# A change to a kernel

A Trainium2 kernel in raw Bass. Each change is traced through the code before it is run; then its result is given, and at the end why.

## The inputs

From the reference program:

~~~python
D_MODEL = 1024
BATCH = 1
SEQ = 512
DEPTH = 2
DEC_BATCH = 8
DEC_SEQ = 1
PAST_LEN = 256
PAGE_SIZE = 128
HEAD_DIM = 64
N_HEADS_A = D_MODEL // HEAD_DIM
N_HEADS_B = D_MODEL // HEAD_DIM
N_KV_B = N_HEADS_B // 4
DILATED = ((128, 1), (512, 4), (2048, 16))
N_DIL = len(DILATED)
BLOCK = 128
ROT_DIM = HEAD_DIM // 4
ROPE_THETA = 500000.0
N_GROUPS = 4
EXPERTS_PER_GROUP = 8
N_EXPERTS = N_GROUPS * EXPERTS_PER_GROUP
TOP_K = 2
D_EXPERT = D_MODEL // 4
N_A_LAYERS = DEPTH // 2
N_B_LAYERS = DEPTH - N_A_LAYERS
SB_BIAS_MIN = 2.0
SB_BIAS_MAX = 8.0
RMS_EPS = 1e-6
NEG_INF = -1e30
kernel_name = "yoco_stickbreak_dilated_hmoe_step"
~~~

The reference program's inputs, by name, type and shape:

~~~text
x_prompt: float32 [1, 512, 1024]
x_sample: float32 [8, 1, 1024]
cache_kv_a: float32 [1, 20, 128, 2, 16, 64]
cache_kv_b1: float32 [8, 128, 2, 4, 64]
cache_kv_b2: float32 [8, 256, 2, 4, 64]
cache_kv_b3: float32 [8, 256, 2, 4, 64]
page_table: int32 [8, 2]
g_attn: float32 [2, 1024]
g_ffn: float32 [2, 1024]
w_qkv_a: float32 [1, 1024, 3072]
w_o_a: float32 [1, 1024, 1024]
sb_bias: float32 [1, 16]
g_kv: float32 [1024]
w_kv_b: float32 [1024, 1536]
k_norm_b: float32 [3, 64]
w_q_b: float32 [1, 1024, 3072]
q_norm_b: float32 [1, 3, 64]
w_o_b: float32 [1, 1024, 1024]
w_router_group: float32 [2, 1024, 4]
b_router_group: float32 [2, 4]
w_router_expert: float32 [2, 1024, 32]
b_router_expert: float32 [2, 32]
w_gate: float32 [2, 32, 1024, 256]
w_up: float32 [2, 32, 1024, 256]
w_down: float32 [2, 32, 256, 1024]
~~~

## The kernel

This version passes the check below. Parts that the changes do not touch are left out, as marked.

~~~python
import math
from contextlib import ExitStack, contextmanager
import numpy as np
import concourse.bass as bass
from concourse import mybir
F32 = mybir.dt.float32
I32 = mybir.dt.int32
ALU = mybir.AluOpType
ACT = mybir.ActivationFunctionType
AX_X = mybir.AxisListType.X
ds = bass.ds
D = 1024
SEQ, DEC = 512, 8
TOK = SEQ + DEC
HALF = TOK // 2
# ... lines 16 to 18 left out
HD = 64
# ... lines 20 to 23 left out
SCALE = HD ** -0.5
EPS = 1e-6
NEG = -1e30
# ... lines 27 to 36 left out
CONST = {}
_at = 0
for _name, _width in (("ident", 128), ("tri", 128), ("strict", 128), ("ones", 128),
                      ("cos", NT * 8), ("sin", NT * 8), ("cosr", NT * 8), ("sinr", NT * 8), ("valid", NT), ("iota", NE), ("iota99", NE),
                      ("iota64", CAP), ("gid", 2 * NT), ("sid", 2 * NT), ("below", 128), ("pidx", 1), ("sel8", DEC), ("eps", 1), ("eps64", NT), ("mhalf", NT),
                      ("m0", 4 * 256), ("m1", 128), ("m2", 128)):
    CONST[_name] = (_at, _at + _width)
    _at += _width
NCONST, NFIRST = _at, CONST["m0"][0]
S1ROWS = PAST // 4 + 1 + PAST // 16 + 1 + 1
def constants():
    c = np.zeros((128, NCONST), np.float32)
    def put(name, a):
        lo, hi = CONST[name]
# ... lines 51 to 59 left out
    half = HD // 8
    inv = np.power(np.float32(500000.0), -np.arange(half, dtype=np.float32) * np.float32(2.0) / np.float32(HD // 4))
# ... lines 62 to 68 left out
    put("valid", np.stack([np.arange(128) < rows for _, rows in TILES], 1))
# ... lines 70 to 75 left out
    m0 = np.full((128, 4, 256), NEG, np.float32)
    for b in range(4):
        if b:
            m0[:, b, 0:128] = np.where(m >= p, 0, NEG)
        m0[:, b, 128:256] = np.where(m <= p, 0, NEG)
    put("m0", m0)
# ... lines 82 to 92 left out
        self.sem, self.total, self.n, self.base = sem, 0, 0, 0
# ... lines 94 to 123 left out
def build(nc, a, outs):
# ... lines 125 to 133 left out
    with ExitStack() as ctx:
        def sb(name, shape, dt=F32, to=ctx):
            return to.enter_context(nc.sbuf_tensor(name, shape, dt))
        live, ended = [[]], []
        def sem(name):
            live[-1].append(nc.alloc_semaphore(name=name))
            return live[-1][-1]
        def scoped(stage):
            def run(*args, **kw):
                live.append([])
                stage(*args, **kw)
                ended.append(live.pop())
            return run
        def clear_ended():
            while ended:
                nc.clear_and_free_semaphores(ended.pop())
# ... lines 150 to 156 stand in the diff
            return cst[:, CONST[name][0]:CONST[name][1]]
        ident, ones = C("ident"), C("ones")
        s_act, s_dve, s_pool = sem("act_steps"), sem("dve_steps"), sem("pool_steps")
        act_do, dve_do, pool_do = Steps(s_act), Steps(s_dve), Steps(s_pool)
        s_const, s_cleared = sem("const_in"), sem("y_rows_cleared")
        s_x = [sem(f"x_in{t}") for t in range(NT)]
        gain_rows = sb("gain_rows", [128, 2, D])
        gain_row2, gain_row = gain_rows[:, 0, :], gain_rows[:, 1, :]
        ss, rs = sb("ss", [128, NT]), sb("rs", [128, NT])
        small = sb("small", [128, 2])
        wts, wts_far = sb("wts", [128, 2, NT]), sb("wts_far", [128, 2, NT])
        router = sb("router", [128, KT * (NG + NE) + NG + NE + KT])
        wr = router[:, 0:KT * (NG + NE)].rearrange("p (k n) -> p k n", k=KT)
# ... lines 170 to 172 left out
        def router_of_layer(layer):
            s_r.append(sem(f"router_in{layer}"))
            s_wr.append(sem(f"router_scaled{layer}"))
            s_ahead.append(sem(f"x_turned_ahead{layer}"))
        def load_router(eng, layer):
            eng.dma_start(router[:, :], a["router"][layer]).then_inc(s_r[layer], 16)
        def scale_router(dve, layer):
            dve.wait_ge(s_r[layer], 16)
            nc.vector.tensor_tensor(wr[:, :, :], wr[:, :, :], r_gain.unsqueeze(2).to_broadcast([128, KT, NG + NE]),
                                    ALU.mult).then_inc(s_wr[layer], 1)
        def keep_busy(n, b):
            for _ in range(n):
                nc.tensor.matmul(bank(b), ident, cst[:, 0:512], start=True, stop=True)
# ... lines 186 to 192 left out
        class Norm:
            count = 0
            def __init__(self, gains):
# ... lines 196 to 198 left out
                self.s_ms, self.s_rstd = (nc.alloc_semaphore(name=f"{n}{self.k}") for n in ("meansq_ready", "rstd_ready"))
                self.s_g = nc.alloc_semaphore(name=f"gain_in{self.k}") if gains else None
# ... lines 201 to 219 left out
        class OutProjection:
# ... lines 221 to 233 left out
                if k >= 2:
                    pe.wait_ge(self.s_added, k - 1)
                for m in pairs:
                    last = nc.tensor.matmul(bank(at + n)[0:TILES[t][1], :], oT[:, m, 128 * t:128 * t + TILES[t][1]], self.w[m][:, 512 * n:512 * n + 512],
                                            start=(m == pairs[0]), stop=(m == pairs[-1]))
                last.then_inc(self.s_done, 1)
            def add(self, dve, turn, i, at=6):
                t, n = i // 2, i % 2
                dve.wait_ge(self.s_done, 2 * (NT - 1) * turn + i + 1)
                xh = x[0:TILES[t][1], t, 512 * n:512 * n + 512]
                nc.vector.tensor_tensor(xh, xh, bank(at + n)[0:TILES[t][1], :], ALU.add).then_inc(self.s_added, 1)
            def added(self, t):
# ... lines 246 to 256 stand in the diff
            p, k = n // 6, n % 6
            return (2 * p + k // 2, k % 2) if k < 4 else (2 * p + k - 4, 2)
        def weight_rows(layer, e, k):
            name, t = (("w_gate", KT), ("w_up", KT), ("w_down", 2))[k]
# ... lines 261 to 272 stand in the diff
                load_piece(eng, layer, HOME.index(i), home(i))
        ARENA = 2 * NT * D
        UW = HD + KQ
        WB = ARENA + KT * TOK
        wB = slots[:, WB:WB + NDIL * KT * UW].rearrange("p (g k n) -> p g k n", g=NDIL, k=KT)
        gcol = sb("gcol", [128, 2, KT])
        s_unit = [nc.alloc_semaphore(name=f"b_w_in{g}") for g in range(NDIL)]
        s_gcol = nc.alloc_semaphore(name="b_weight_gains_in")
        def load_unit(sp, j, g):
            sp.dma_start(wB[:, g], a["unit_weights_b"][j, g]).then_inc(s_unit[g], 16)
        def unit_pieces(g):
            lo, hi = WB + g * KT * UW, WB + (g + 1) * KT * UW
            return [last_piece(i) for i in range(lo // PIECE, -(-hi // PIECE))]
        yr = slots[:, 0:ARENA].rearrange("p (k n) -> p k n", n=D)
        y_last, sel_T = flat(oT)[:, 2 * D:3 * D], flat(oT)[:, 3 * D:3 * D + TOK]
        s_back = []
        def rows_of_layer(layer):
            s_back.append([nc.alloc_semaphore(name=f"y_back{t}_{layer}") for t in range(NT)])
# ... lines 291 to 294 left out
        def last_pair(t, rows, b, sig):
# ... lines 296 to 298 left out
            last.then_inc(sig, 1)
        rows_of_layer(0)
        phA = ExitStack()
        live.append([])
        xnT = sb("xnT_a", [128, KT, TOK], to=phA)
        EARLY_B = (ARENA + KT * TOK) // PIECE
        EARLY_A = DEC * NCH * D // PIECE
        vres = slots[:, 0:EARLY_A * PIECE].rearrange("p (u n) -> p u n", u=DEC * NCH)
# ... lines 307 to 313 left out
        work = slots[:, EARLY_A * PIECE:]
# ... lines 315 to 326 left out
        with ExitStack() as ph, nc.Block() as block:
# ... lines 328 to 377 left out
            def _(sp):
# ... lines 379 to 383 left out
                sp.dma_start(cst[:, 0:128], a["const"][:, 0:128]).then_inc(s_ident, 16)
# ... lines 385 to 390 left out
                sp.dma_start(cst[:, 128:NFIRST], a["const"][:, 128:NFIRST]).then_inc(s_const, 16)
# ... lines 392 to 401 left out
                for n in range(NPAIR):
# ... lines 403 to 405 left out
                                sp.wait_ge(s_qr, 1)
                                sp.dma_start(qa_rows, qrow).then_inc(s_qst, 16)
                                sp.wait_ge(s_qst, 16)
                            for b in queries[n]:
                                query(b)
                        if n < LAST:
                            sp.wait_ge(s_proj, 6 * n + 2 * m + 2)
                            load_qkv(m, n + 1)
                    if n == LAST:
                        sp.wait_ge(s_proj, 6 * NPAIR)
                        out_a.load(sp, 1, range(NPAIR // 2))
                    if n == 1:
                        out_a.load(sp, 0, (4, 5, 6))
# ... lines 419 to 425 stand in the diff
                        sp.dma_start(dst_p[:, :, c, 128 * n:128 * n + 128], kv_tok[:, c, 0:4, :]).then_inc(s_kvo, 16)
                        dst_s = a_sample[0, :, 0].rearrange("b c h e -> b c (h e)")
                        sp.dma_start(dst_s[:, c, 128 * n:128 * n + 128], kv_tok[0:DEC, c, 4, :]).then_inc(s_kvo, 16)
                sp.wait_ge(s_scan, 4 * NPAIR)
                norm.load(sp)
                sp.wait_ge(s_zero, 1)
                for r in range(0, 2 * TOK, 128):
                    n = min(128, 2 * TOK - r)
                    sp.dma_start(y_rows[r:r + n, :], gain_row2[0:n, :]).then_inc(s_cleared, 16)
# ... lines 435 to 441 stand in the diff
                def turn_in(t):
                    rows = TILES[t][1]
                    pe.wait_ge(s_xn, t + 2)
                    if t >= 2:
                        pe.wait_ge(s_ev, t - 1)
                    for k in range(KT):
                        last = nc.tensor.transpose(turned_bank(t)[:, k, 0:rows], xn[0:rows, t % 2, k:D:KT], ident[0:rows, 0:rows])
                    last.then_inc(s_tp, 1)
                def project(m, n):
                    pe.wait_ge(s_w[m], 16 * n + 16)
                    if m == 0 and n:
                        pe.wait_ge(s_kve, 4 * n)
                    if m == 2:
                        pe.wait_ge(s_kve, 4 * n + 2)
                    half = SEQ // 2 if m == 0 else HALF
                    for h in range(2):
# ... lines 458 to 464 left out
                        for k in range(KT):
                            last = nc.tensor.matmul(bank(6 + h)[:, 0:half], wA[:, m, k, :],
                                                    xnT[:, k, half * h:half * h + half],
# ... lines 468 to 476 left out
                for _ in range(5):
# ... lines 478 to 499 left out
                for n in range(NPAIR):
# ... lines 501 to 519 left out
                    else:
# ... lines 521 to 533 left out
                        nc.tensor.matmul(tails[:, 0:128], C("tri"), sps[:, 0:128], start=True, stop=False, skip_group_check=True)
                        nc.tensor.matmul(tails[:, 0:128], ones, sps[:, 128:256], start=False, stop=True, skip_group_check=True)
                        nc.tensor.matmul(tails[:, 128:256], C("tri"), sps[:, 128:256], start=True, stop=True,
# ... lines 537 to 592 left out
            def _(act):
                act_do.on(act)
                def proj_copy(m, n, h):
                    act.wait_ge(s_proj, 6 * n + 2 * m + h + 1)
                    half = SEQ // 2 if m == 0 else HALF
                    nc.scalar.activation(qkvT[:, m, half * h:half * h + half], bank(6 + h)[:, 0:half],
# ... lines 599 to 607 left out
                for n in range(NPAIR):
                    for h in range(2):
# ... lines 610 to 612 left out
                        nc.scalar.activation(rest[:, h, :], z, ACT.Sigmoid, bias=nbias[:, head], scale=-SCALE).then_inc(s_sg, 1)
                        nc.scalar.activation(beta[:, h, :], z, ACT.Sigmoid, bias=bias[:, head], scale=SCALE).then_inc(s_sg, 1)
# ... lines 615 to 645 left out
            def _(dve):
# ... lines 647 to 654 left out
                def copy_turned(t):
                    rows = TILES[t][1]
                    dve.wait_ge(s_tp, t + 1)
                    nc.vector.tensor_tensor(xnT[:, :, 128 * t:128 * t + rows], turned_bank(t)[:, :, 0:rows],
                                            gain_a[:, :].unsqueeze(2).to_broadcast([128, KT, rows]), ALU.mult).then_inc(s_ev, 1)
# ... lines 660 to 670 left out
                dve.wait_ge(s_const, 16)
                dve.wait_ge(s_tables, 32)
                dve_do(nc.vector.tensor_copy(ptf[:, 0, :], ptab[:, :]))
                dve_do(nc.vector.tensor_scalar(ptf[:, 0, :], ptf[:, 0, :], 2.0 * PAGE, C("pidx"), ALU.mult, ALU.add))
# ... lines 675 to 678 left out
                for n, at in enumerate((0, 384, 896)):
                    ins = nc.vector.tensor_scalar(keep[:, at:at + 128], C("below"), -1.0, 1.0, ALU.mult, ALU.add)
# ... lines 681 to 702 left out
                for n in range(NPAIR):
                    if n == LAST:
# ... lines 705 to 708 left out
                        dve_do(nc.vector.tensor_scalar(zw, zw, SCALE, None, ALU.mult))
                        dve.wait_ge(s_tables, 32)
                        dve_do(nc.vector.tensor_tensor(zf, zf, bias[:, :].unsqueeze(1).to_broadcast([128, NCH * DEC, NH]), ALU.add))
# ... lines 712 to 774 left out
            def _(pool):
# ... lines 776 to 795 left out
                for n in range(NPAIR):
                    next_keys(units_in(n, 0))
                    for h in range(2):
                        pool.wait_ge(s_sg, 4 * n + 2 * h + 2)
                        for lo, step in DIAGONALS:
                            d = sr[:, :, h, :].rearrange("p x (k m) -> p x k m", m=128)[:, :, lo // 128:lo // 128 + step // 128 + 1:step // 128, :]
                            nc.gpsimd.tensor_tensor(d, d, C("below").unsqueeze(1).unsqueeze(1).to_broadcast([128, 2, 2, 128]),
# ... lines 803 to 817 left out
        ended.append(live.pop())
# ... lines 819 to 822 left out
        def moe(layer, norm):
            L = str(layer)
            def lsem(n):
                return sem(f"{n}_{L}")
            over_i = sb("over_i" + L, [1, NOVER + 1], I32, to=phM)
            early = (NHOME, EARLY_B)[layer]
            s_gate_up_in, s_down_in = s_gin[layer], s_din[layer]
            with ExitStack() as ph, nc.Block() as block:
                oT_flat = flat(oT)
                xnT = [oT_flat[:, D * w:D * w + D].rearrange("p (k m) -> p k m", k=KT) for w in range(2)]
                xsT = [oT_flat[:, D * (2 + w):D * (3 + w)].rearrange("p (k c) -> p k c", k=KT) for w in range(2)]
                xs = [sb(f"xs{w}_" + L, [2 * CAP, D], to=ph) for w in range(2)]
                ysb = [sb(f"ysb{w}_" + L, [2 * CAP, D], to=ph) for w in range(2)]
                spare = sb("spare" + L, [128, 4, D], to=ph)
# ... lines 837 to 843 stand in the diff
                taken = [0, 0]
                def table(half, rows, *shape):
                    lo = taken[half]
                    taken[half] = lo + math.prod(shape)
                    assert taken[half] <= PIECE
                    dims = "abcd"[:len(shape)]
                    return scratch[0:rows, half, lo:taken[half]].rearrange(
                        f"p ({' '.join(dims)}) -> p {' '.join(dims)}", **dict(zip(dims, shape)))
                LAST = NE // 2 - 1
                def gate_up_of(w):
                    return w.rearrange("p (k f) -> p k f", k=KT)
                def down_of(w):
                    return w.rearrange("p (f d) -> p f d", f=2)
# ... lines 857 to 912 left out
                def turn_half(pe, w, half, sig):
                    for i in range(HALFK):
                        out, rows = bank(2 + half)[:, 128 * i:128 * i + 128], xs[w][:, HALFK * half + i:D:KT]
                        if half == 0 and i == 0:
# ... lines 917 to 919 left out
                    last.then_inc(sig, 1)
                def copy_half(w, half):
                    return nc.scalar.activation(xsT[w][:, HALFK * half:HALFK * half + HALFK, :].rearrange("p k c -> p (k c)"),
                                                bank(2 + half), ACT.Copy)
                def gate_up(pe, gate, up, q, x, sig):
# ... lines 925 to 928 left out
                    last.then_inc(sig, 1)
                def turn_h(pe, q, sig, product=False):
# ... lines 931 to 936 left out
                    last.then_inc(sig, 1)
                def down(pe, wt, q, sig):
# ... lines 939 to 942 left out
                    last.then_inc(sig, 1)
# ... lines 944 to 979 left out
                def _(sp):
                    def load_extra(i):
                        load_piece(sp, layer, HOME.index(NHOME + i), extra[i])
                    open_ring(sp, s_ye + [o_dn, o_ye, o_free])
                    load_first(sp, layer, range(early, min(early + 2, NHOME)))
# ... lines 985 to 987 left out
                    load_first(sp, layer, range(early + 2, NHOME))
# ... lines 989 to 1011 left out
                    for n in range(RING, PIECES):
                        used(n - RING)
                        load_piece(sp, layer, n, ring[n % RING])
# ... lines 1015 to 1019 left out
                    for i in range(ARENA // PIECE):
# ... lines 1021 to 1030 left out
                    with further_blocks(sp, lambda: all_down(sp), epilogue=add_far_rows) as (m, _):
# ... lines 1032 to 1036 left out
                def _(pe):
# ... lines 1038 to 1058 left out
                    nc.tensor.matmul(ranks[:, 0:NT * NE], C("strict"), flat(picked), start=True, stop=False, skip_group_check=True)
                    for t in range(NT - 1):
                        later = NT - 1 - t
                        last = nc.tensor.matmul(ranks[:, NE * (t + 1):NE * NT].rearrange("p (u e) -> p u e", u=later), ones,
                                                picked[:, t, :].unsqueeze(1).to_broadcast([128, later, NE]),
# ... lines 1064 to 1077 left out
                    keep_busy(1, 0)
                    tables(bank(7), at, [lambda rows, c, q=q: who[0:rows, c, q].rearrange("p s i -> p (s i)") for q in range(2)],
                           NE, halves=2).then_inc(s_tab, 1)
                    keep_busy(3, 0)
                    pe.wait_ge(s_nv, 1)
                    nc.tensor.matmul(bank(5)[:, 0:NE + 1], nov[:, 1, :], C("strict")[0:NE, 0:NE + 1],
                                     start=True, stop=True).then_inc(s_ob, 1)
                    keep_busy(1, 0)
                    pe.wait_ge(s_xs[0], 16)
                    for half in range(2):
                        turn_half(pe, 0, half, s_xt)
                    def experts(v):
                        n, b = v // 2, v % 2
# ... lines 1091 to 1097 stand in the diff
                            pe.wait_ge(s_xs[1 - b], 16 * (n + b) + 16)
                            for half in range(2):
                                turn_half(pe, 1 - b, half, s_xt)
                        for q in range(2):
                            pe.wait_ge(s_h[q], v + 1)
                            turn_h(pe, q, s_ht[q])
                        for q in range(2):
# ... lines 1105 to 1111 stand in the diff
                            pe.wait_ge(s_sel, 1)
                            for t, rows in TILES:
                                last = nc.tensor.transpose(bank(2 + t // 4)[:, 128 * (t % 4):128 * (t % 4) + rows],
                                                           sel[0:rows, t].rearrange("p q c -> p (q c)"), ident[0:rows, 0:rows])
                            last.then_inc(s_selt, 1)
                    for v in range(NE // 2):
                        experts(v)
                    if layer == 0:
                        keep_busy(2, 0)
                    def over_tables():
                        for q in range(2):
                            pe.wait_ge(s_ye[q], NE + 1)
                        pe.wait_ge(s_at, 3)
                        tables(bank(7), at, [lambda rows, c: owho[0:rows, c].rearrange("p s i -> p (s i)")], 2 * NOVER).then_inc(s_tab, 1)
                    with further_blocks(pe, over_tables) as (m, _):
# ... lines 1127 to 1140 left out
                def _(act):
# ... lines 1142 to 1156 left out
                    for half in range(2):
                        act.wait_ge(s_xt, half + 1)
                        copy_half(0, half).then_inc(s_xe[0], 1)
                    def experts(v, n, b, last_pair=False, stored=None):
# ... lines 1161 to 1163 left out
                        if not last_pair:
                            for half in range(2):
                                act.wait_ge(s_xt, 2 * v + half + 3)
                                copy_half(1 - b, half).then_inc(s_xe[1 - b], 1)
# ... lines 1168 to 1187 left out
                    with further_blocks(act) as (m, _):
# ... lines 1189 to 1197 left out
                def _(dve):
                    dve_do.on(dve)
                    V = nc.vector
                    def first(p, dst, src, n, mx, ix, eq):
# ... lines 1202 to 1204 left out
                        dve_do(V.tensor_tensor(eq, src, st[:, mx, p].unsqueeze(2).to_broadcast(shape), ALU.is_equal))
                        dve_do(V.scalar_tensor_tensor(out=eq, in0=eq, scalar=-99.0, in1=C("iota99")[:, 0:n].unsqueeze(1).to_broadcast(shape),
                                                      op0=ALU.mult, op1=ALU.add))
                        dve_do(V.tensor_reduce(st[:, ix, p], eq, AX_X, ALU.min))
                        dve_do(V.tensor_tensor(dst, C("iota")[:, 0:n].unsqueeze(1).to_broadcast(shape),
                                               st[:, ix, p].unsqueeze(2).to_broadcast(shape), ALU.is_equal))
                    def choose(p):
# ... lines 1212 to 1215 left out
                        dve_do(V.tensor_tensor(ep.rearrange("p t (g e) -> p t g e", g=NG),
                                               lg[:, p, NG:].rearrange("p t (g e) -> p t g e", g=NG),
                                               g4[:, 1, p].unsqueeze(3).to_broadcast([128, tiles, NG, EPG]), ALU.add))
# ... lines 1219 to 1240 left out
                    V.tensor_tensor(g4[:, 2], lg[:, :, 0:NG], st[:, 0, :].unsqueeze(2).to_broadcast([128, NT, NG]),
# ... lines 1242 to 1244 left out
                    for n, name in enumerate(("gid", "sid")):
                        ins = V.tensor_tensor(who[:, :, :, n, :].rearrange("p c q i -> p c i q"),
                                              oh[:, 0:2].rearrange("p k t (i q) -> p (k t) i q", q=2),
                                              C(name).unsqueeze(2).unsqueeze(3).to_broadcast([128, 2 * NT, NE // 2, 2]), ALU.mult)
                    dve_do(ins)
                    dve.wait_ge(s_rk, 1)
                    dve_do(V.tensor_tensor(own[:, :, :], oh[:, 0:2].rearrange("p k t e -> p k (t e)"),
                                           bank(6)[:, 0:NT * NE].unsqueeze(1).to_broadcast([128, 2, NT * NE]), ALU.mult))
                    dve_do(V.reduce_sum(place[:, :], own[:, :, :].rearrange("p k (t e) -> p (k t) e", e=NE), AX_X))
                    for k in range(2):
                        c = slice(NT * k, NT * k + NT)
                        V.tensor_tensor(at[:, c, :], C("iota64").unsqueeze(1).to_broadcast([128, NT, CAP]),
                                        place[:, c].unsqueeze(2).to_broadcast([128, NT, CAP]), ALU.is_equal).then_inc(s_at, 1)
# ... lines 1258 to 1278 left out
                    dve_do(V.tensor_tensor(ovm[:, :, :], ovb[0:1, 1:NE + 1].unsqueeze(1).to_broadcast([1, NOVER, NE]),
                                           C("iota")[0:1, 0:NOVER].unsqueeze(2).to_broadcast([1, NOVER, NE]), ALU.is_le))
# ... lines 1281 to 1291 left out
                    dve_do(V.tensor_tensor(share[:, :, :, :], oh[:, 0:2, :, NE - 2:NE], wts[:, :, :].unsqueeze(3).to_broadcast([128, 2, NT, 2]), ALU.mult))
                    dve_do(V.tensor_tensor(wts[:, :, :], wts[:, :, :], kept[:, 1], ALU.mult))
                    picks = [sel[:, :, :, :], who[:, :, :, :, :].rearrange("p c q n i -> p (c q n i)").rearrange("p (t q c) -> p t q c", t=NT, q=2)]
                    for k in range(2):
                        ins = V.tensor_tensor(picks[k], at[:, NT * k:NT * k + NT, :].unsqueeze(2).to_broadcast([128, NT, 2, CAP]),
                                              share[:, k].unsqueeze(3).to_broadcast([128, NT, 2, CAP]), ALU.mult)
# ... lines 1298 to 1302 left out
                    def over_places():
# ... lines 1304 to 1306 left out
                        over_do(V.tensor_tensor(tmp[:, :, :], rank[:, :].rearrange("p (t e) -> p t e", e=NE),
                                                far[:, :].unsqueeze(1).to_broadcast([128, NT, NE]), ALU.add))
                        over_do(V.scalar_tensor_tensor(out=tmp[:, :, :], in0=rank[:, :].rearrange("p (t e) -> p t e", e=NE), scalar=float(CAP),
                                                       in1=tmp[:, :, :], op0=ALU.is_ge, op1=ALU.mult))
                        over_do(V.tensor_tensor(own[:, :, :], oh[:, 0:2].rearrange("p k t e -> p k (t e)"),
                                                flat(tmp).unsqueeze(1).to_broadcast([128, 2, NT * NE]), ALU.mult))
                        over_do(V.reduce_sum(place[:, :], own[:, :, :].rearrange("p k (t e) -> p (k t) e", e=NE), AX_X))
                        over_do(V.tensor_scalar(place[:, :], place[:, :], -float(NOROW), None, ALU.add))
                        over_do(V.scalar_tensor_tensor(out=blk, in0=C("iota")[:, 0:NOVER].unsqueeze(1).to_broadcast(wide), scalar=float(CAP),
                                                       in1=place[:, :].unsqueeze(2).to_broadcast(wide), op0=ALU.mult, op1=ALU.is_le))
                        over_do(V.reduce_sum(flat(st[:, 0:2, :]), blk, AX_X))
                        over_do(V.scalar_tensor_tensor(out=blk, in0=C("iota")[:, 0:NOVER].unsqueeze(1).to_broadcast(wide), scalar=1.0,
                                                       in1=flat(st[:, 0:2, :]).unsqueeze(2).to_broadcast(wide), op0=ALU.add, op1=ALU.is_equal))
                        for n, name in enumerate(("gid", "sid")):
                            over_do(V.tensor_tensor(owho[:, :, n, :], blk, C(name).unsqueeze(2).to_broadcast(wide), ALU.mult))
                        over_do(V.tensor_scalar(flat(st[:, 0:2, :]), flat(st[:, 0:2, :]), -float(CAP), float(CAP), ALU.mult, ALU.add))
                        over_do(V.tensor_tensor(place[:, :], place[:, :], flat(st[:, 0:2, :]), ALU.add))
                        V.tensor_tensor(at[:, :, :], C("iota64").unsqueeze(1).to_broadcast([128, 2 * NT, CAP]),
                                        place[:, :].unsqueeze(2).to_broadcast([128, 2 * NT, CAP]), ALU.is_equal).then_inc(s_at, 1)
# ... lines 1326 to 1354 left out
                    with further_blocks(dve, over_places, epilogue=add_far_rows) as (m, _):
                        dve.wait_ge(o_free, m + 1)
                        V.tensor_copy(oidx[:, :].unsqueeze(2), otab[:, :, ds(m, 1)]).then_inc(o_row, 1)
# ... lines 1358 to 1364 left out
                def _(pool):
# ... lines 1366 to 1405 left out
                    with further_blocks(pool, over_rows_free, count) as (m, _):
# ... lines 1407 to 1425 left out
            with ExitStack() as ph, nc.Block() as block:
# ... lines 1427 to 1434 left out
                def _(sp):
# ... lines 1436 to 1445 left out
                def _(pe):
# ... lines 1447 to 1459 left out
                def _(pool):
# ... lines 1461 to 1464 left out
                def _(act):
# ... lines 1466 to 1474 left out
                def _(dve):
# ... lines 1476 to 1509 left out
        def layer_b(norm, next_norm):
            STEPS, STEP0 = (4, 2, 2), (0, 4, 6)
            NSTEP, NPART, NCHUNK = sum(STEPS), 8, NT
            UQ = UW // 4
            arena, xT = slots[:, 0:ARENA], slots[:, ARENA:WB].rearrange("p (k m) -> p k m", k=KT)
# ... lines 1515 to 1522 left out
            live.append([])
            with ExitStack() as ph, nc.Block() as block:
                sc = [arena[:, 0:4096].rearrange("p (h b k) -> p h b k", h=4, b=4),
                      arena[:, 4096:6144].rearrange("p (h b k) -> p h b k", h=4, b=4),
                      arena[:, 6144:8192].rearrange("p (h b k) -> p h b k", h=4, b=4)]
                pT = arena[:, 8192:10240].rearrange("p (i n) -> p i n", i=2)
                tok = sb("tok", [128, NDIL, NT, UW], to=ph)
                vo = sb("vo", [128, 2, NDIL, 4, HD], to=ph)
                qT = sb("qT", [128, 2, SEQ], to=ph)
                kT = sb("kT", [128, SEQ], to=ph)
                rsq = sb("rsq", [128, 1], to=ph)
                mx = sb("mx", [128, NDIL, 4, 4], to=ph)
                mo = sb("mo", [128, 2, 4, 4], to=ph)
                mres = sb("mres", [128, 4, 4], to=ph)
                sums = sb("sums", [128, 2, NDIL, 2, 4], to=ph)
                far_out = sb("far_out", [128, 2, 4, 2], to=ph)
                far_in = sb("far_in", [128, 2, 4, 2], to=ph)
# ... lines 1540 to 1545 stand in the diff
                sq = late[:, ends[0]:ends[1]].rearrange("p (t n) -> p t n", t=NT)
                rp = late[:, ends[1]:ends[2]].rearrange("p (i t h e) -> p i t h e", i=4, t=NT, h=5)
                gn = late[:, ends[2]:ends[3]].rearrange("p (i g e) -> p i g e", i=2, g=NDIL)
                gain = late[:, ends[3]:ends[4]].rearrange("p (g n) -> p g n", g=NDIL)
                junk = flat(sq)[:, 0:D]
                PROD_BANK, TURN_BANK = (0, 2, 6, 4, 2), (4, 2, 6, 4, 2)
                s_lp = sem("b_last_pair_done")
                s_kvo = [sem(f"b_kv_stored{g}") for g in range(NDIL)]
                s_cb, s_xt, s_xc, s_gn, s_gain, s_rso, s_rsi, s_ws, s_proj, s_ev, s_rope, s_kk = (
                    sem("b_" + n) for n in ("y_added", "x_turned", "xT_ready", "head_gains_in", "gain_ready",
                                            "rstd_out", "rstd_by_residue", "weights_scaled", "proj_done", "proj_copied", "rope_done",
                                            "k_doubled"))
                s_fs, s_fo, s_inv, s_ib, s_ibc = (sem("b_" + n) for n in ("far_sums", "far_sums_out", "sums_inverted",
# ... lines 1559 to 1566 left out
                def p_blocks(s):
                    if s < 2:
                        return [(s + 1, r, 0, r) for r in range(4)]
                    return [(0, b, 128 * half, 2 * (b - 2 * (s - 2)) + half) for b in (2 * s - 4, 2 * s - 3) for half in range(2) if b or half]
                @block.sync
                def _(sp):
# ... lines 1573 to 1595 left out
                        sp.wait_ge(s_mo, 32 * j + 32)
                        sp.dma_start(mo[:, 1], m_rows[1].rearrange("(t p) h -> p t h", p=128)).then_inc(s_mi, 16)
                    def far_sums(j, pair):
                        sp.wait_ge(s_fs, 2 * j + pair + 1)
                        sp.dma_start(sum_rows[pair].rearrange("(i r) h -> i r h", r=4), far_out[:, pair]).then_inc(s_fo, 16)
                        sp.wait_ge(s_fo, 16 * (2 * j + pair) + 16)
                        sp.dma_start(far_in[:, pair], sum_rows[pair].rearrange("(t p) h -> p t h", p=128)).then_inc(s_fi[pair], 16)
                    def load_past(c, dst):
                        def rows(cache, step):
                            src = a[cache] if step == 1 else a[cache][:, 0:PAST:step]
                            return src.rearrange("b s c h e -> s b c (h e)")[:, :, c, :]
                        sp.dma_start(dst[:, :, 0, :], rows("cache_kv_b1", 1)).then_inc(s_past[c], 16)
                        sp.dma_start(dst[0:n1 - 1, :, 1, :], rows("cache_kv_b2", 4)).then_inc(s_past[c], 16)
# ... lines 1609 to 1614 stand in the diff
                    sp.dma_start(rs_rows.rearrange("(t p) -> p t", p=128), rs[:, 0:4], allow_slow_non_contiguous=True).then_inc(s_rso, 16)
                    sp.wait_ge(s_rso, 16)
                    sp.dma_start(rsr[:, :], rs_rows.rearrange("(i r) -> i r", r=4)).then_inc(s_rsi, 16)
                    load_router(sp, 1)
                    next_weights(1, 0)
                    next_weights(1, 1)
                    for j in range(NKV):
                        store_kv(j, 0)
                        store_kv(j, 1)
                        near_max(j)
                        if j < NKV - 1:
                            next_weights(j + 1, 2)
# ... lines 1627 to 1644 left out
                def _(pe):
# ... lines 1646 to 1691 left out
                    def scores(j, g, s):
                        step = NSTEP * j + STEP0[g] + s
                        if s == 0:
                            pe.wait_ge(s_tbc, 3 * (3 * j + g) + 3)
                        if step:
                            pe.wait_ge(s_sev, step)
# ... lines 1698 to 1700 left out
                        pair, half = (s // 2, s % 2) if g == 0 else (s, 0)
# ... lines 1702 to 1709 left out
                        elif half == 0:
# ... lines 1711 to 1748 left out
                    def spread_inverse(j, pair):
# ... lines 1750 to 1752 left out
                        for b in range(4):
                            for h in range(2):
                                last = nc.tensor.matmul(bank(3)[64 * h:64 * h + 64, 128 * b:128 * b + 128],
                                                        inverse[:, pair, b, h:h + 1].to_broadcast([128, HD]), ident, start=True, stop=True)
# ... lines 1757 to 1848 left out
                def _(act):
# ... lines 1850 to 1894 left out
                def _(dve):
# ... lines 1896 to 1907 left out
                    def scale(j, g):
                        dve.wait_ge(s_unit[g], 16 * j + 16)
                        for i, (lo, hi) in enumerate(((0, 2 * HD), (2 * HD, UW))):
                            w = wB[:, g, :, lo:hi]
                            V.tensor_tensor(w, w, gcol[:, i].unsqueeze(2).to_broadcast([128, KT, hi - lo]), ALU.mult).then_inc(s_ws, 1)
# ... lines 1913 to 1926 left out
                        if c < 4:
                            r = (rsr if g else rs)[:, c:c + 1]
                            V.tensor_scalar(tok[:, g, c, HD:], bank(i % 2)[:, HD:UW], r, None, ALU.mult)
                            V.tensor_scalar(vo[:, j % 2, g, c, :], bank(i % 2)[:, 0:HD], r, None, ALU.mult).then_inc(s_ev, 1)
                        else:
                            if n == 0:
                                for q in range(4):
                                    ins = V.tensor_copy(rsq[32 * q:32 * q + DEC, :], rs[0:DEC, 4:5])
                                dve_do(ins)
                            for q in range(4):
                                r = slice(32 * q, 32 * q + DEC)
                                ins = V.tensor_scalar(tok[0:DEC, g, 4, UQ * q:UQ * q + UQ], bank(i % 2)[r, 0:UQ], rsq[r, :], None, ALU.mult)
                            ins.then_inc(s_ev, 1)
# ... lines 1940 to 1958 stand in the diff
                        ins = V.tensor_reduce(top.rearrange("p b h -> p h b"), dst, AX_X, ALU.max)
                        if done:
                            ins.then_inc(done, 1)
                        else:
                            dve_do(ins)
                    def far_max(j):
                        V.tensor_tensor(mres[:, :, :], mx[:, 1], mx[:, 2], ALU.max).then_inc(s_mr, 1)
                        dve.wait_ge(s_mr, j + 1)
                        dve.wait_ge(s_mi, 32 * j + 16)
                        dve_do(V.tensor_tensor(neg[:, 0], mres[:, :, :], mo[:, 0], ALU.max))
                        V.tensor_scalar(neg[:, 0], neg[:, 0], -1.0, None, ALU.mult).then_inc(s_nr, 1)
                    def near_max(j):
# ... lines 1971 to 2016 left out
                    V.tensor_scalar(gain[:, :, HD:].rearrange("p g (h e) -> p g h e", h=4),
                                    gn[:, 1].unsqueeze(2).to_broadcast([128, NDIL, 4, HD]), HD ** 0.5, None, ALU.mult).then_inc(s_gain, 1)
# ... lines 2019 to 2096 left out
                def _(pool):
# ... lines 2098 to 2103 left out
                    def front(j, g):
# ... lines 2105 to 2115 left out
                        pool_do(P.tensor_tensor(ss, ss, C("eps64").unsqueeze(2).to_broadcast(shape), ALU.add))
                        pool_do(P.tensor_tensor(ss, ss, C("mhalf").unsqueeze(2).to_broadcast(shape), ALU.pow))
                        k4 = kq.rearrange("p t (h e) -> p t h e", h=5)
                        pool_do(P.tensor_tensor(k4, k4, s4[:, :, :, 0:1].to_broadcast([128, NT, 5, HD]), ALU.mult))
                        pool_do(P.tensor_tensor(kq, kq, gain[:, g, :].unsqueeze(1).to_broadcast([128, NT, KQ]), ALU.mult))
                        x1, x2 = k4[:, :, :, 0:8], k4[:, :, :, 8:16]
                        cos, sin = (C(m).rearrange("p (t e) -> p t e", e=8).unsqueeze(2).to_broadcast([128, NT, 5, 8])
# ... lines 2123 to 2134 left out
            ended.append(live.pop())
            weights_of_layer(1)
            SLOTS, QROWS = 128 + S1ROWS, NDIL * DEC
            with ExitStack() as ph, nc.Block() as block:
# ... lines 2139 to 2151 left out
                                             "keys_copied_dve", "keys_copied_act", "scores_done", "max_ready", "exp_ready", "sums_inverted"))
                s_pt, s_pd, s_pa, s_pv, s_ohc, s_ot, s_fin = (
                    sem("bs_" + n) for n in ("p_turned", "p_copied_dve", "p_copied_act", "pv_done", "heads_copied", "heads_turned", "o_ready"))
                def scores_of(q):
                    return bank(5)[:, SLOTS * q:SLOTS * q + SLOTS]
                def keys_bank(b):
                    return bank(b % 4)[:, 0:2 * SLOTS].rearrange("p (m s) -> p m s", m=2)
                @block.sync
                def _(sp):
                    for c, dst in ((0, past_k), (1, past_v)):
                        for g, lo, hi in ranges:
                            sp.dma_start(dst[hi - 1:hi, :, 1, :], kv_out[g][1][:, :, c].rearrange("b a h e -> a b (h e)")).then_inc(s_own[c], 16)
                        if c == 0:
# ... lines 2165 to 2170 stand in the diff
                def _(pe):
                    def turn_keys(b):
                        if b >= 4:
                            pe.wait_ge(s_ka if b % 2 else s_kd, (b - 4) // 2 + 1)
                        for m in range(2):
                            for tile, rows in ((0, 128), (1, S1ROWS)):
                                last = nc.tensor.transpose(keys_bank(b)[:, m, 128 * tile:128 * tile + rows],
                                                           past_k[0:rows, b, tile, 128 * m:128 * m + 128], ident[0:rows, 0:rows])
                        last.then_inc(s_kt, 1)
                    out_b.product(pe, 1, 0)
                    out_b.product(pe, 1, 1)
                    pe.wait_ge(s_past[0], 48)
                    pe.wait_ge(s_own[0], 48)
# ... lines 2184 to 2249 left out
                def _(dve):
                    dve_do.on(dve)
                    V = nc.vector
                    rows_of = [slice(64 * half, 64 * half + 64) for half in range(2)]
# ... lines 2254 to 2263 left out
                    for m in range(2):
                        for half, r in enumerate(rows_of):
                            h = 8 * m + 4 * half
# ... lines 2267 to 2274 left out
                    V.tensor_scalar(sml[:, 1, :], sml[:, 0, :], -SCALE, None, ALU.mult).then_inc(s_mm, 1)
# ... lines 2276 to 2300 left out
                def _(act):
# ... lines 2302 to 2311 left out
                    for q in range(2):
                        nc.scalar.activation(pr[:, q, :], scores_of(q), ACT.Exp, bias=sml[:, 1, q:q + 1], scale=SCALE,
# ... lines 2314 to 2322 left out
                def _(pool):
# ... lines 2324 to 2334 left out
        rows_of_layer(1)
        with ExitStack() as phB:
            layer_b(norm_b, norm_ffn1)
        with ExitStack() as phM:
            moe(1, norm_ffn1)
_INS = ["x_prompt", "x_sample", "cache_kv_a", "cache_kv_b1", "cache_kv_b2", "cache_kv_b3", "page_table", "g_attn", "g_ffn",
        "w_qkv_a", "w_o_a", "sb_bias", "g_kv", "w_kv_b", "k_norm_b", "w_q_b", "q_norm_b", "w_o_b", "w_router_group",
        "b_router_group", "w_router_expert", "b_router_expert", "w_gate", "w_up", "w_down"]
_OUTS = [(1, SEQ, D), (DEC, 1, D), (1, 1, SEQ, 2, NH, HD), (1, DEC, 1, 2, NH, HD),
         (1, 128, 2, NKV, HD), (DEC, 1, 2, NKV, HD), (1, SEQ, 2, NKV, HD), (DEC, 1, 2, NKV, HD),
         (1, SEQ, 2, NKV, HD), (DEC, 1, 2, NKV, HD)]
def kernel(**inputs):
    import numpy as _np
# ... lines 2348 to 2354 stand in the diff
    lay_out(given)
    for name, arr in given.items():
        arrays[f"in_{name}"] = arr
        aps[name] = nc.dram_tensor(f"in_{name}", arr.shape, _mybir.dt.from_np(arr.dtype), kind="ExternalInput").ap()
    outs = [nc.dram_tensor(f"out_{i}", shape, _mybir.dt.float32, kind="ExternalOutput").ap() for i, shape in enumerate(_OUTS)]
    build(nc, aps, outs)
    r = _run(nc, [arrays], core_ids=[0])
    return tuple(r.results[0][f"out_{i}"] for i in range(len(_OUTS)))
~~~

## The check

Each version is built for the chip and then run in the instruction-level simulator with its race detector on. The run must end, and the outputs must be finite and agree with the reference within bounds. A version can fail by a data race, a semaphore race, a deadlock, NaN or inf, wrong values, a read of memory that it has not written, or a refusal by the build. The simulator fills memory that was never written with NaN and refuses most reads of bytes that still belong to an earlier tile. The race detector takes semaphore waits and drains, with what follows from them, as order. Queue order serves between TensorE's matmuls and transposes, except in the row-tile case below; on another engine it does not order a compute instruction's write after an earlier compute instruction's read, whatever the distance. It also counts as data races, when nothing orders them, two engines on one PSUM bank and 32-partition quadrant, reads included; two matmuls from different row tiles of one tiling mode into one bank and quadrant; and two Pool instructions in which different Q7 cores both read or both write the same 16 partitions, the cores being counted from each operand's start partition. A wait on an engine's compute instruction covers its earlier compute instructions. Most reads of SBUF or PSUM bytes last written under another tensor's name are refused, padding included.

## Change 1, to the kernel above

~~~diff
--- before.py
+++ after.py
@@ -150,7 +150,7 @@
         ps = ctx.enter_context(nc.psum_tensor("ps", [128, 8 * 512], F32))
         def bank(b, n=1):
             return ps[:, 512 * b:512 * (b + n)]
-        cst = sb("cst", [128, NCONST])
+        cst = sb("cst", [128, NFIRST])
         x = sb("x", [128, NT, D])
         oT = sb("oT", [128, NPAIR, TOK])
         def C(name):
@@ -246,11 +246,14 @@
                 return self.total + 2 if t == NT - 1 else self.total - 2 * (NT - 1) + 2 * t + 2
         PIECE = 2 * D
         slots = sb("slots", [128, 12 * PIECE])
-        RING = 18
-        HOME = (5, 6, 9, 10, 11, 12, 0, 1, 2, 3, 4, 7, 8, 13, 14, 15, 16, 17)
+        apart = sb("apart", [128, 2, PIECE])
+        RING = 20
         NHOME = 12
+        APART = (18, 19)
+        HOME = (0, 1, 2, 3, 4, 7, 8, 5, 6, 18, 19, 9, 10, 11, 12, 13, 14, 15, 17, 16)
+        SIGNALS = 7
         def home(i):
-            return slots[:, PIECE * i:PIECE * i + PIECE]
+            return apart[:, i - APART[0]] if i in APART else slots[:, PIECE * i:PIECE * i + PIECE]
         def last_piece(i):
             return max(range(HOME.index(i), 3 * NE, RING))
         def piece(n):
@@ -261,12 +264,12 @@
             return a[name][layer, ds(e, 1)].rearrange("a (p t) f -> p (a t f)", t=t)
         s_gin, s_din = [], []
         def weights_of_layer(layer):
-            s_gin.append([nc.alloc_semaphore(name=f"gate_up_in{s}_{layer}") for s in range(6)])
-            s_din.append([nc.alloc_semaphore(name=f"down_in{s}_{layer}") for s in range(6)])
+            s_gin.append([nc.alloc_semaphore(name=f"gate_up_in{s}_{layer}") for s in range(SIGNALS)])
+            s_din.append([nc.alloc_semaphore(name=f"down_in{s}_{layer}") for s in range(SIGNALS)])
         weights_of_layer(0)
         def load_piece(eng, layer, n, dst):
             e, k = piece(n)
-            sig = s_din[layer][e % 6] if k == 2 else s_gin[layer][e % 6]
+            sig = s_din[layer][e % SIGNALS] if k == 2 else s_gin[layer][e % SIGNALS]
             eng.dma_start(dst, weight_rows(layer, e, k)).then_inc(sig, 16)
         def load_first(eng, layer, homes):
             for i in homes:
@@ -419,7 +422,6 @@
                         out_a.load(sp, 1, (7,))
                     elif n == 2:
                         load_router(sp, 0)
-                        sp.dma_start(cst[:, NFIRST:], a["const"][:, NFIRST:]).then_inc(s_const, 16)
                     sp.wait_ge(s_kve, 4 * n + 4)
                     for c in range(2):
                         dst_p = a_prompt[0, 0].rearrange("(t p) c h e -> p t c (h e)", p=128)
@@ -435,7 +437,8 @@
                 sp.wait_ge(s_pv, 2)
                 sp.wait_ge(s_av, NPAIR)
                 load_first(sp, 0, range(NHOME))
-                sp.wait_ge(s_const, 32)
+                load_first(sp, 0, APART)
+                sp.wait_ge(s_const, 16)
                 sp.wait_ge(s_kvo, 64 * NPAIR)
             @block.tensor
             def _(pe):
@@ -837,7 +840,7 @@
                 xn = [spare[:, w, :] for w in range(NT - 2)] + ysb
                 scratch = sb("scratch" + L, [128, 2, PIECE], to=ph)
                 extra = [flat(spare[:, 0:2]), flat(spare[:, 2:4]), flat(gain_rows), oT_flat[:, 0:2 * D], scratch[:, 0], scratch[:, 1]]
-                ring = [home(i) if i < NHOME else extra[i - NHOME] for i in HOME]
+                ring = [home(i) if i < NHOME or i in APART else extra[i - NHOME] for i in HOME]
                 over_w = [home(5), home(6), extra[0]]
                 over_xT = extra[1][:, 0:D].rearrange("p (k c) -> p k c", k=KT)
                 over_row = extra[1][:, D:2 * D]
@@ -1091,7 +1094,7 @@
                         pe.wait_ge(s_xe[b], 2 * n + 2)
                         for q in range(2):
                             e = 2 * v + q
-                            pe.wait_ge(s_gate_up_in[e % 6], 32 * (e // 6) + 32)
+                            pe.wait_ge(s_gate_up_in[e % SIGNALS], 32 * (e // SIGNALS) + 32)
                             gate_up(pe, gate_up_of(ring[(6 * v + 2 * q) % RING]), gate_up_of(ring[(6 * v + 2 * q + 1) % RING]), q,
                                     xsT[b][:, :, CAP * q:CAP * q + CAP], s_gu[q])
                         if v < LAST:
@@ -1105,7 +1108,7 @@
                             e = 2 * v + q
                             pe.wait_ge(s_ye[q], 2 * v + 1)
                             pe.wait_ge(s_he[q], v + 1)
-                            pe.wait_ge(s_down_in[e % 6], 16 * (e // 6) + 16)
+                            pe.wait_ge(s_down_in[e % SIGNALS], 16 * (e // SIGNALS) + 16)
                             down(pe, down_of(ring[(6 * v + 4 + q) % RING]), q, s_dn[q])
                         if v == LAST - 1:
                             pe.wait_ge(s_xe[1 - b], 2 * (n + b) + 2)
@@ -1540,6 +1543,10 @@
                 inverse = sb("inverse", [128, 2, 4, 2], to=ph)
                 neg = sb("neg", [128, 2, 4, 4], to=ph)
                 rsr = sb("rsr", [128, 4], to=ph)
+                masks = sb("masks", [128, NCONST - NFIRST], to=ph)
+                def mask(name):
+                    return masks[:, CONST[name][0] - NFIRST:CONST[name][1] - NFIRST]
+                s_mask = sem("b_masks_in")
                 ends = [0]
                 for width in (NT * KQ, 4 * NT * 5 * 8, 2 * NDIL * HD, NDIL * KQ):
                     ends.append(ends[-1] + width)
@@ -1609,6 +1616,7 @@
                         sp.dma_start(dst[n1:n1 + n2 - 1, :, 1, :], rows("cache_kv_b3", 16)).then_inc(s_past[c], 16)
                     load_unit(sp, 0, 1)
                     load_unit(sp, 0, 2)
+                    sp.dma_start(masks[:, :], a["const"][:, NFIRST:]).then_inc(s_mask, 16)
                     sp.dma_start(gn[:, 0], a["k_norm_b"].partition_broadcast(128)).then_inc(s_gn, 16)
                     sp.dma_start(gn[:, 1], a["q_norm_b"][0].partition_broadcast(128)).then_inc(s_gn, 16)
                     sp.wait_ge(norm.s_rstd, NT)
@@ -1940,19 +1948,21 @@
                     def soft(j, g, s, done=None):
                         step = NSTEP * j + STEP0[g] + s
                         dve.wait_ge(s_qk, step + 1)
+                        if step == 0:
+                            dve.wait_ge(s_mask, 16)
                         if step == NSTEP * j and j:
                             dve.wait_ge(s_tp, 2 * NPART * j)
                         pair, half = (s // 2, s % 2) if g == 0 else (s, 0)
                         if g:
                             dst = sc[g][:, 2 * pair:2 * pair + 2]
                             V.scalar_tensor_tensor(out=dst.rearrange("p h b k -> p (h b) k"), in0=bank(4, 2).rearrange("p (x k) -> p x k", k=128),
-                                                   scalar=SCALE, in1=C(f"m{g}").unsqueeze(1).to_broadcast([128, 8, 128]),
+                                                   scalar=SCALE, in1=mask(f"m{g}").unsqueeze(1).to_broadcast([128, 8, 128]),
                                                    op0=ALU.mult, op1=ALU.add).then_inc(s_sev, 1)
                             top = mx[:, g, :, 2 * pair:2 * pair + 2]
                         else:
                             dst = sc[0][:, 2 * pair:2 * pair + 2, 2 * half:2 * half + 2, :]
                             V.scalar_tensor_tensor(out=dst.rearrange("p h b k -> p h (b k)"), in0=bank(4, 2).rearrange("p (h x) -> p h x", h=2),
-                                                   scalar=SCALE, in1=C("m0")[:, 512 * half:512 * half + 512].unsqueeze(1).to_broadcast([128, 2, 512]),
+                                                   scalar=SCALE, in1=mask("m0")[:, 512 * half:512 * half + 512].unsqueeze(1).to_broadcast([128, 2, 512]),
                                                    op0=ALU.mult, op1=ALU.add).then_inc(s_sev, 1)
                             top = mx[:, 0, 2 * half:2 * half + 2, 2 * pair:2 * pair + 2]
                         dve.wait_ge(s_sev, step + 1)
@@ -2165,6 +2175,7 @@
                             sp.dma_start(q_tok[:, :], q_rows.rearrange("g b j n -> (g b) (j n)")).then_inc(s_qin, 16)
                     next_norm.load(sp)
                     load_first(sp, 1, range(ARENA // PIECE))
+                    load_first(sp, 1, APART)
                     sp.wait_ge(s_kt, DEC)
                     load_first(sp, 1, range(ARENA // PIECE, EARLY_B))
                 @block.tensor
@@ -2348,7 +2359,7 @@
     import concourse.bacc as _bacc
     from concourse import mybir as _mybir
     from concourse.bass_utils import run_bass_kernel_spmd as _run
-    nc = _bacc.Bacc("TRN2", target_bir_lowering=False, num_devices=1)
+    nc = _bacc.Bacc("TRN2", target_bir_lowering=False, num_devices=1, dynamic_dma_scratch_size=4096)
     arrays, aps = {}, {}
     given = {name: _np.ascontiguousarray(inputs[name]) for name in _INS}
     given["const"] = constants()
~~~

### Trace

1. Hunks in order.
 - `cst` shrinks to `NFIRST` columns, losing m0, m1 and m2: 1280 fp32 per partition, 5 KiB.
 - New `apart` [128, 2, 2048], 16 KiB. `RING` 18→20, new `HOME`, `SIGNALS = 7`; `home` serves 18 and 19 from `apart`.
 - `s_gin` and `s_din` go from 6 to 7 semaphores, indexed `e % SIGNALS`.
 - The second const DMA is removed. The end wait goes 32→16, and `load_first(sp, 0, APART)` is added.
 - `ring` admits APART. The PE waits use 7.
 - Layer B gets `masks`, `mask()` and `s_mask`, with a load on sp and a wait in `soft`; `in1` is redirected.
 - `load_first(sp, 1, APART)` is added; DMA scratch becomes 4096.

2. Is `cst` still read beyond its end? `keep_busy` reads `cst[:, 0:512]`. The four leading 128-wide entries fill 512, so this is inside `NFIRST`. The printed mask reads are the two in `soft`, both moved to `mask()`. `mask("m0")` starts at 0, `m1` at 1024, `m2` at 1152, ending at 1280, the width of `masks`. The source is `a["const"][:, NFIRST:]`, of equal width.

3. Removed DMA: `s_const` now totals 16 from `cst[:, 128:NFIRST]`. The printed waits ask for 16 in the dve block and now 16 on sp, so both can be met. Any wait in omitted lines is unknown.

4. Mask arrival: `masks` is loaded with `.then_inc(s_mask, 16)`, and `soft` waits `s_mask, 16` only at `step == 0`. Could another group come first? `STEP0` is (0, 4, 6), so step 0 is j=0, g=0, s=0. `scores` waits `s_sev >= step` and `soft` waits `s_qk >= step + 1`, so the step numbers are in execution order. Step 0 precedes every later mask read on the same engine, and one DMA supplies the full 16. The operand is fp32 SBUF beside one PSUM input, which VectorE accepts (the Trainium skill's PSUM page allows one PSUM tensor input).

5. Space: the persistent change is +16 − 5 KiB of tensors, with 12 KiB released if the scratch was the usual 16 KiB. That nets −1 KiB elsewhere and +4 KiB inside layer B's first block, where `masks` returns. Several layer B allocations are omitted, so the total cannot be formed. Whether 4096 bytes suffice for the Pool queue's descriptors is likewise not shown.

6. Ring map: `HOME` has 20 distinct entries, 0 to 19. Homes 0–11 map to slots, 12–17 to `extra[0]`–`extra[5]`, 18–19 to `apart`. First trip v=0: gates use ring 0..3 (homes 0,1,2,3), downs ring 4,5 (homes 4,7). v=1 uses 6..11 (homes 8,5,6,18,19,9). v=3 starts at 18 (homes 17,16) and wraps to 0. PE and loader both use n % 20. Addresses agree.

7. Early loads: `apart` 18 and 19 are pieces 9 and 10, i.e. the up weight of expert 3 and the down weight of expert 2. Layer 0 loads them once at the end of the attention block. Layer 1 loads them after `moe(0)`, on bytes no printed line of layer B uses. `EARLY_B` = (10240 + 4160) // 2048 = 7, so layer 1 still loads homes 7..11 inside `moe`. `last_piece` and `unit_pieces` recompute from `HOME` and `RING`. Each of the first 20 pieces is requested once.

8. Does the semaphore rotation match the ring? Sharing is between expert e and e+7. Before, e+6 lay exactly 18 pieces later, equal to `RING`, so `used(n - RING)` freed the very piece whose signal was reused. By `piece(n)`, with e = 2v or 2v+1:
 - even gate/up: 6v, 6v+1; expert 2v+7 has 6v+20, 6v+21. Distance 20.
 - odd gate/up: 6v+2, 6v+3; expert 2v+8 has 6v+24, 6v+25. Distance 22.
 - odd down: 6v+5; expert 2v+8 has 6v+28. Distance 23.
 - even down: 6v+4; expert 2v+7 has 6v+18+5 = 6v+23. Distance 19, less than 20.

 The three other cases reuse a signal only after the older piece, or a later one, is freed. The even down does not.

9. Follow the even down at v=0. Expert 0's down is piece 4, on `s_down_in[0]`; PE waits `16 * (0 // 7) + 16` = 16. Expert 7's down is piece 23: 7 % 7 = 0, the same semaphore, another +16. The loader runs `used(3)` and then `load_piece(sp, layer, 23, ring[3])`. Piece 3 is expert 1's up weight, last read by `gate_up` with q=1. That precedes `turn_h` and the wait on `s_down_in[0]` in PE order. So piece 23 may be in flight before PE passes its wait for piece 4.

10. Could something else show that piece 4 has landed? It has no printed wait on sp; its only printed consumer wait is PE's own. Earlier calls `used(0)`..`used(2)` cover gate pieces. At v=1, piece 10 (expert 2) and piece 29 (expert 9) share `s_down_in[2]`; piece 29 is issued after `used(9)`, expert 3's up weight, while PE's target is 16. At v=12, piece 76 (expert 24) and piece 95 (expert 31) share index 3; piece 95 follows `used(75)`, and PE waits for 64. This is the last such pair. Loads v=0..12 all have it, in both layers.

11. Does queue order save it? The Trainium skill's DMA page says completion is not FIFO per issuing engine. It warns that two DMAs in flight on one semaphore can fill the count between them, so that a `>=` wait passes before the first has landed. With 16 engine increments from each of pieces 4 and 23, the wait for 16 can be met by a mixture if nothing else shows that piece 4 has landed. The body of `used` is in omitted lines. Only if it made a gate piece wait for its pair's down product would the race close; a test of the `gate_up` product does not close it.

12. Data side: piece 23 overwrites `ring[3]`, not `ring[4]`, so the target address itself is freed by `used(3)`. The fault lies in the signal, and it comes before any visible wrong number.

13. Weighing: the distance of 19 against a ring of 20 recurs on every even down and is the strongest finding. Layer B space and the smaller scratch stay open, with no printed evidence of failure. The forecast is a semaphore race on `s_down_in`, first met in `moe` of layer 0.

Verdict before the run: it fails with a semaphore race (chance of passing: 17 in 100).

### Result

The version failed with a semaphore race.

~~~text
SemaphoreRace: PE (I-2782) waits for semaphore $126 down_in4_0 >= 16, which can be met by SP (I-2228) (incremented it to 16) and also by SP (I-2267) (incremented it to 32): on hardware the wait may pass after either.
~~~

## Trying a fix

Step 8 found it: `down_in4_0` counts expert 4's piece 16 (to 16) and expert 11's piece 35 (to 32), 19 apart under `SIGNALS = 7`. A repair needs same-signal pieces at least `RING` 20 apart; eight signals give 24 for every kind.

~~~diff
--- before.py
+++ after.py
@@ -252,5 +252,5 @@
         APART = (18, 19)
         HOME = (0, 1, 2, 3, 4, 7, 8, 5, 6, 18, 19, 9, 10, 11, 12, 13, 14, 15, 17, 16)
-        SIGNALS = 7
+        SIGNALS = 8
         def home(i):
             return apart[:, i - APART[0]] if i in APART else slots[:, PIECE * i:PIECE * i + PIECE]
~~~

With eight signals, piece n shares one with piece n - 24, while `used(n - 20)` tests a later piece in PE order. Even a down piece then waits for the next pair's gate product, behind the older down wait. All printed waits derive counts from `SIGNALS`. The cost is two more semaphores per layer; the total is not printed, though 256 exist. SBUF space and the 4096-byte scratch are unchanged, and a later fault could still be hidden. Passing is likely. Chance of passing: 84 in 100.

The patched version passed the check.

The run confirms that eight signals cure the race in the simulator; the patched version was not run on a chip. It costs two semaphores per layer. Gate signals, with 20 and 22 from one gate piece to the next, did not need the eighth if `used` waits for the product that reads the piece. An even expert's up piece is only 19 before the next gate piece on its signal, but `gate_up` follows one wait for both pieces. "A repair needs" is too strong: a loader wait would serve too. "All printed waits derive counts from `SIGNALS`" holds only for the weight waits in `experts`. What `used` tests is left out, so that part was a guess.

## Why change 1 failed

The Trainium skill's DMA page gives the rule: two DMAs in flight on one semaphore can together satisfy the earlier wait early. The later load has to be ordered after that wait, or after the increments that it counted. A chip could therefore run `down` before its weights land (not run). Before the change, six signals and a ring of 18 made each reuse wait for the same piece to be freed.

The trace in hindsight. The forecast was right, by the true cause; step 8's distance of 19 against 20 decided it.

Step 13 is false in "recurs on every even down": experts 26, 28 and 30 would need partners 33, 35 and 37, beyond expert 31, so 13 of 16 have that distance, as step 10 counted. Step 10's "`used(0)`..`used(2)` cover gate pieces" is loose: piece 1 is expert 0's up weight. Step 8's "The three other cases reuse a signal only after the older piece, or a later one, is freed" misses the up piece 6v+1, whose signal the gate piece 6v+20 reuses after `used(6v)`. If `used` waits for the product that reads the gate piece, that reuse is safe, because PE's wait for both pieces comes first.

Step 9 followed index 0, while the message names index 4. Pieces 4 and 10 are loaded in the attention block and piece 16 inside `moe`; why index 4 is reported, and whether indices 0 and 2 race too, is not shown.

Step 11 rested on the left-out `used`; the result shows it gave no saving order. Its "Only if" is too strict: a wait on the loader for the older down load's own increments would close the race too. The patched version's pass settles step 5's space and scratch doubts for the check.

To carry over. When a ring's length or the number of rotating DMA semaphores changes, compute for each kind of piece the distance to the next load on its semaphore. Check that what the loader waits for comes after the consumer's earlier wait on that semaphore, or after the increments which that wait counted.
